# A change to a kernel

A Trainium2 kernel in raw Bass for eight cores. Each change is traced through the code before it is run; then its result is given, and at the end why.

## The inputs

From the reference program:

~~~python
D_MODEL = 1024
BATCH = 8
SEQ = 2048
DEPTH = 1
DEC_BATCH = 128
DEC_SEQ = 1
N_META = 16
CHUNK = 64
HA = 4
DKA = 128
DVA = 128
CONV_A = 4
C_A = 2 * HA * DKA + HA * DVA
HB = 4
DKB = 128
DVB = 256
GATE_RANK = 16
GLA_GATE_NORM = 16.0
D_FF = 2816
CONV_F = 3
EPS = 1e-6
PROJ_SIZES = [HA * DKA, HA * DKA, HA * DVA, HA * DVA, HA, HA,
              HB * DKB, HB * DKB, HB * DVB, HB * DVB, GATE_RANK, D_MODEL, D_MODEL]
D_IN = int(sum(PROJ_SIZES))
def setup_inputs(seed: int = 0) -> dict:
    key = jax.random.key(seed)
    ks = jax.random.split(key, 32)
    nrm = lambda k, s, sc: jax.random.normal(k, s, jnp.float32) * sc
    gain = lambda k, s: 1.0 + 0.01 * jax.random.normal(k, s, jnp.float32)
    dt = jnp.exp(jax.random.uniform(ks[10], (DEPTH, HA), jnp.float32) * (jnp.log(0.1) - jnp.log(1e-3)) + jnp.log(1e-3))
    return {
        'x_prompt': nrm(ks[0], (BATCH, SEQ, D_MODEL), 1.0),
        'x_sample': nrm(ks[1], (DEC_BATCH, DEC_SEQ, D_MODEL), 1.0),
        'state_delta': nrm(ks[2], (DEPTH, DEC_BATCH, HA, DKA, DVA), 0.1),
        'state_delta_conv': nrm(ks[3], (DEPTH, DEC_BATCH, CONV_A - 1, C_A), 1.0),
        'state_gla': nrm(ks[4], (DEPTH, DEC_BATCH, HB, DKB, DVB), 0.1),
        'state_ffn_conv': nrm(ks[5], (DEPTH, DEC_BATCH, CONV_F - 1, D_FF), 1.0),
        'meta_tokens': nrm(ks[6], (N_META, D_MODEL), 1.0),
        'norm_mix': gain(ks[7], (DEPTH, D_MODEL)),
        'w_in': nrm(ks[8], (DEPTH, D_MODEL, D_IN), D_MODEL ** -0.5),
        'w_conv_a': nrm(ks[9], (DEPTH, CONV_A, C_A), CONV_A ** -0.5),
        'a_log': jnp.log(jax.random.uniform(ks[11], (DEPTH, HA), jnp.float32, 1.0, 16.0)),
        'dt_bias': dt + jnp.log(-jnp.expm1(-dt)),
        'w_gk2': nrm(ks[12], (DEPTH, GATE_RANK, HB * DKB), GATE_RANK ** -0.5),
        'b_gk': nrm(ks[13], (DEPTH, HB * DKB), 0.1),
        'onorm_a': gain(ks[14], (DEPTH, DVA)),
        'onorm_b': gain(ks[15], (DEPTH, DVB)),
        'w_a_out': nrm(ks[16], (DEPTH, HA * DVA, D_MODEL), (HA * DVA) ** -0.5),
        'w_b_out': nrm(ks[17], (DEPTH, HB * DVB, D_MODEL), (HB * DVB) ** -0.5),
        'w_o': nrm(ks[18], (DEPTH, D_MODEL, D_MODEL), D_MODEL ** -0.5),
        'norm_ffn': gain(ks[19], (DEPTH, D_MODEL)),
        'w_ffn_in': nrm(ks[20], (DEPTH, D_MODEL, 2 * D_FF), D_MODEL ** -0.5),
        'w_conv_f': nrm(ks[21], (DEPTH, CONV_F, D_FF), CONV_F ** -0.5),
        'b_conv_f': nrm(ks[22], (DEPTH, D_FF), 0.01),
        'w_ffn_out': nrm(ks[23], (DEPTH, D_FF, D_MODEL), D_FF ** -0.5),
        'norm_final': gain(ks[24], (D_MODEL,)),
    }
~~~

## The kernel

This version passes the check below. Parts that the changes do not touch are left out, as marked.

~~~python
import numpy as np
import concourse.bass as bass
import concourse.mybir as mybir
from concourse.bass_utils import run_bass_kernel_spmd
from contextlib import ExitStack
F32 = mybir.dt.float32
BF16 = mybir.dt.bfloat16
AF = mybir.ActivationFunctionType
ALU = mybir.AluOpType
D = 1024
NPC = 2064
NT = 2080
DEC0 = 2064
TILES = [(0, 16)] + [(16 + 128 * i, 128) for i in range(16)] + [(2064, 16)]
SLABS = [(416 * s, 416) for s in range(5)]
QA, KA, VA, ZA, BA, AA, QB, KB, VB, RB, LRB, GA, GB, WEND = 0, 512, 1024, 1536, 2048, 2052, 2056, 2568, 3080, 4104, 5128, 5144, 6168, 7192
DFF = 2816
NF = 22
GRP = 6
# ... lines 20 to 68 left out
def build():
# ... lines 70 to 74 left out
    with st:
        sb = SbAlloc(nc)
        PB = [st.enter_context(nc.psum_tensor("pb%d" % b, [128, 512], F32)) for b in range(8)]
        stage_sems, n_sem = [], [0]
        def sem(name):
            n_sem[0] += 1
            stage_sems.append(nc.alloc_semaphore(name="%s_%d" % (name, n_sem[0])))
            return stage_sems[-1]
# ... lines 83 to 91 left out
        def mm(out, lhsT, rhs, first=True, last=True):
            return pe.matmul(out, lhsT=lhsT, rhs=rhs, start=first, stop=last)
        def tr(out, in_, ident):
            return pe.transpose(out, in_, ident)
        def af(out, in_, func, **kw):
            return act.activation(out=out, in_=in_, func=func, **kw)
        def tt(out, in0, in1, op):
            return dve.tensor_tensor(out=out, in0=in0, in1=in1, op=op)
        def ts(out, in0, s1, op0, s2=None, op1=None):
            if op1 is None:
                return dve.tensor_scalar(out=out, in0=in0, scalar1=s1, scalar2=None, op0=op0)
            return dve.tensor_scalar(out=out, in0=in0, scalar1=s1, scalar2=s2, op0=op0, op1=op1)
        def stt(out, in0, scalar, in1, op0, op1):
            return dve.scalar_tensor_tensor(out=out, in0=in0, scalar=scalar, in1=in1, op0=op0, op1=op1)
# ... lines 106 to 119 left out
        eps_col = sb("eps_col", [128, 4], F32)
# ... lines 121 to 250 left out
        wcount = [0, 0, 0]
        wnext = [0]
        def plan_jobs(parts):
            plan = []
            for n in parts:
                s = wnext[0] % 3
                wnext[0] += 1
                wcount[s] += 16 * n
                plan.append((s, wcount[s]))
            return plan
# ... lines 261 to 271 left out
        wsl = alloc_wsl()
# ... lines 273 to 280 left out
        wplan = plan_jobs([1, 1, 1, 1])
# ... lines 282 to 299 left out
        def pool_qkv():
# ... lines 301 to 305 left out
            for cc in range(12):
# ... lines 307 to 309 left out
                pool.tensor_copy(out=decpre[:, cc, :], in_=p[:, 3 + DEC0:3 + NT]).then_inc(g_pre, 1)
                if cc == 5:
                    pool.wait_ge(p_pre, 20)
                    pool.dma_start(out=wsl[wplan[3][0]][:, :, 0:8], in_=w_in_blk(BA, 8)).then_inc(wld[wplan[3][0]], 16)
        def pe_qkv():
# ... lines 315 to 322 left out
            def proj(cc):
                slot, target = wplan[cc // 4]
                pe.wait_ge(wld[slot], target)
# ... lines 326 to 346 left out
            slot, target = wplan[3]
            pe.wait_ge(wld[slot], target)
# ... lines 349 to 366 left out
        def act_qkv():
            for cc in range(12):
                act.wait_ge(p_prev, cc + 1)
                af(prevT[:, cc, :, :].rearrange("p a b -> p (a b)"), PB[4 + cc % 2][:, 0:48], AF.Copy).then_inc(a_prev, 1)
            def ev_pre(cc):
                for s, (c0, n) in enumerate(SLABS):
# ... lines 373 to 379 left out
                    af(pre[cc % 2][:, 3 + c0:3 + c0 + n], PB[idx % 4][:, 0:n], AF.Copy).then_inc(a_pre, 1)
            def silu(cc):
                act.wait_ge(d_cv, cc + 1)
                if cc >= 8:
                    af(qkv(cc, slice(0, NT)), cv[:, :], AF.Silu)
                    af(decq[:, cc, :], cv[:, DEC0:NT], AF.Silu).then_inc(a_sv, 1)
# ... lines 386 to 391 left out
                af(sq[cc % 2][:, :], sv[cc % 2][:, :], AF.Square).then_inc(a_sq2, 1)
# ... lines 393 to 395 left out
            for cc in range(12):
                if cc + 2 < 12:
                    ev_pre(cc + 2)
                if cc < 8:
                    for s, (c0, n) in enumerate(SLABS):
# ... lines 401 to 404 left out
                        af(rn[r % 2][:, 0:n], PB[4 + r % 2][:, 0:n], AF.Ln, bias=eps_col[:, 0:1]).then_inc(a_lns, 1)
                        act.wait_ge(a_lns, r + 1)
                        if cc < 4:
                            af(rn[r % 2][:, 0:n], rn[r % 2][:, 0:n], AF.Exp, scale=-0.5, bias=eps_col[:, 1:2]).then_inc(a_rn, 1)
                        else:
                            af(rn[r % 2][:, 0:n], rn[r % 2][:, 0:n], AF.Exp, scale=-0.5).then_inc(a_rn, 1)
                if cc + 1 < 12:
                    silu(cc + 1)
        def dve_qkv():
            def conv(cc):
                p = pre[cc % 2]
                dve.wait_ge(a_pre, 5 * cc + 5)
                if cc == 0:
                    dve.wait_ge(a_prev, 12)
                if cc >= 1:
                    dve.wait_ge(a_sv, cc)
                ts(cv[:, 0:NPC], p[:, 0:NPC], wcaT[:, cc, 0:1], ALU.mult)
                ts(cv[:, DEC0:NT], p[:, 3 + DEC0:3 + NT], wcaT[:, cc, 3:4], ALU.mult).then_inc(d_cvs, 1)
                for i in range(1, 4):
                    dve.wait_ge(d_cvs, 3 * cc + i)
                    stt(cv[:, 0:NPC], p[:, i:i + NPC], wcaT[:, cc, i:i + 1], cv[:, 0:NPC], ALU.mult, ALU.add)
                    j = stt(cv[:, DEC0:NT], prevT[:, cc, i - 1, :], wcaT[:, cc, i - 1:i], cv[:, DEC0:NT], ALU.mult, ALU.add)
                    j.then_inc(d_cvs if i < 3 else d_cv, 1)
            conv(0)
            for cc in range(12):
                if cc + 1 < 12:
                    conv(cc + 1)
                if cc < 8:
                    for s, (c0, n) in enumerate(SLABS):
                        r = 5 * cc + s
                        dve.wait_ge(a_rn, r + 1)
                        tt(qkv(cc, slice(c0, c0 + n)), sv[cc % 2][:, c0:c0 + n], rn[r % 2][:, 0:n], ALU.mult).then_inc(d_qk, 1)
                    tt(decq[:, cc, :], sv[cc % 2][:, DEC0:NT], rn[r % 2][:, DEC0 - c0:NT - c0], ALU.mult).then_inc(d_qk, 1)
# ... lines 438 to 476 left out
        g_zero, g_col, p_G, d_tm, a_Ds, d_A0, p_tA, a_B0, d_P0 = (sem(x) for x in "g_zero g_col p_G d_tm a_Ds d_A0 p_tA a_B0 d_P0".split())
        d_tm2, a_D2, p_XZ, a_A, d_B, p_Y, d_P = (sem(x) for x in "d_tm2 a_D2 p_XZ a_A d_B p_Y d_P".split())
        p_kv, a_vb, d_kd, a_kbg, d_qg, p_uw, a_u, d_wT, p_kq, d_atm = (sem(x) for x in "p_kv a_vb d_kd a_kbg d_qg p_uw a_u d_wT p_kq d_atm".split())
        p_wS, d_vn, p_kvo, d_S, a_Sbf, a_ss, a_ol, a_or, d_on, p_ot, a_oT = (sem(x) for x in "p_wS d_vn p_kvo d_S a_Sbf a_ss a_ol a_or d_on p_ot a_oT".split())
        ld_S = [sem("ld_S%d" % i) for i in range(2)]
        st_S = [sem("st_S%d" % i) for i in range(2)]
        p_ks, d_er, a_di, p_bc, a_dt, d_Sn, p_qs, a_od = (sem(x) for x in "p_ks d_er a_di p_bc a_dt d_Sn p_qs a_od".split())
# ... lines 484 to 494 left out
        def act_scalars():
# ... lines 496 to 498 left out
            af(V(32, 36), V(32, 36), AF.Exp).then_inc(s_act, 1)
            act.wait_ge(s_act, 2)
            af(V(32, 36), V(32, 36), AF.Ln, bias=eps_col[:, 2:3]).then_inc(s_act, 1)
            act.wait_ge(s_dve, 3)
            af(V(20, 24), V(12, 16), AF.Exp).then_inc(s_act, 1)
            af(V(24, 28), V(32, 36), AF.Exp).then_inc(s_act, 1)
            act.wait_ge(s_dve, 5)
            af(scd[0:16, 20:24], scd[0:16, 8:12], AF.Exp).then_inc(s_act, 1)
        def dve_scalars():
# ... lines 508 to 523 left out
            tt(V(32, 36), V(16, 20), V(12, 16), ALU.subtract).then_inc(s_dve, 1)
            dve.wait_ge(s_act, 5)
            tt(V(28, 32), V(0, 4), V(20, 24), ALU.mult).then_inc(s_dve, 1)
            dve.tensor_copy(out=scd[0:16, 0:12], in_=sca[0:16, 17, 0:12]).then_inc(s_dve, 1)
            dve.wait_ge(s_act, 6)
            tt(scd[0:16, 32:36], scd[0:16, 20:24], scd[0:16, 4:8], ALU.mult).then_inc(s_dve, 1)
# ... lines 530 to 538 left out
            tt(dvb[:, :, :], decq[:, 8:12, :], dbc[:, 128:192].rearrange("p (h b) -> p h b", h=4), ALU.mult).then_inc(s_dve, 1)
# ... lines 540 to 737 left out
        def act_Ds(ti):
# ... lines 739 to 742 left out
            af(Ds[0:n, :, 0:n], tm[0:n, :, 0:n], AF.Exp, scale=-1.0).then_inc(a_Ds, 1)
        def act_B0(ti):
# ... lines 745 to 748 left out
            af(B[0][0:n, :, 0:n], pbf(3).rearrange("p (h c) -> p h c", h=8)[0:n, 0:4, 0:n], AF.Copy).then_inc(a_B0, 1)
# ... lines 750 to 762 left out
        def act_A(ti, k):
# ... lines 764 to 770 left out
            af(A[(k + 1) % 2][0:n, :, 0:n], heads(2)[0:n, :, 0:n], AF.Copy).then_inc(a_A, 1)
# ... lines 772 to 787 left out
        def act_u(ti):
# ... lines 789 to 792 left out
            af(u[ti % 2][0:n, :, :], heads(4)[0:n, :, :], AF.Copy).then_inc(a_u, 1)
        def act_Sbf(ti, ci):
# ... lines 795 to 797 left out
            af(Sbf[:, :, :], S[:, :, :], AF.Copy).then_inc(a_Sbf, 1)
        def act_norm_o(ti):
# ... lines 800 to 808 left out
            af(t[0:n, 12:13], eps_col[0:n, 0:1], AF.Copy).then_inc(a_ss, 1)
            act.wait_ge(a_ss, ti + 1)
            af(t[0:n, 4:8], t[0:n, 0:4], AF.Ln, scale=1.0 / 128, bias=eps_col[0:n, 0:1]).then_inc(a_ol, 1)
            act.wait_ge(a_ol, ti + 1)
            af(t[0:n, 8:12], t[0:n, 4:8], AF.Exp, scale=-0.5).then_inc(a_or, 1)
        def act_oT(ti):
# ... lines 815 to 818 left out
            af(oaT[:, :, c0:c0 + n], pbf(6).rearrange("p (h c) -> p h c", h=8)[:, 0:4, 0:n], AF.Copy).then_inc(a_oT, 1)
        def act_dec(b, h, step):
            k = 4 * b + h
            if step == 0:
# ... lines 823 to 825 left out
                af(ddiag[:, :], ident_f[:, :], AF.Copy, scale=derr[:, k:k + 1]).then_inc(a_di, 1)
            elif step == 1:
# ... lines 828 to 830 left out
                af(dtmp[:, :], PB[7][:, 0:128], AF.Copy, scale=decq[:, 4 + h, b:b + 1]).then_inc(a_dt, 1)
            else:
                act.wait_ge(p_qs, k + 1)
                af(odec[:, h * 16 + b:h * 16 + b + 1], PB[7][:, 449:450], AF.Copy).then_inc(a_od, 1)
        def act_delta():
# ... lines 836 to 870 left out
            af(fin[:, 64:128], PB[7][:, 0:64], AF.Ln, scale=1.0 / 128, bias=eps_col[:, 0:1]).then_inc(a_df, 1)
            act.wait_ge(a_df, 1)
            af(fin[:, 64:128], fin[:, 64:128], AF.Exp, scale=-0.5).then_inc(a_df, 1)
# ... lines 874 to 895 left out
        def dve_P0(ti):
# ... lines 897 to 900 left out
            tt(P[0][0:n, :, 0:n], pbf(3).rearrange("p (h c) -> p h c", h=8)[0:n, 0:4, 0:n],
               ident_f[0:n, 0:n].unsqueeze(1).broadcast_to([n, 4, n]), ALU.add).then_inc(d_P0, 1)
# ... lines 903 to 907 left out
        def dve_P(ti, k):
# ... lines 909 to 911 left out
            tt(P[(k + 1) % 2][0:n, :, 0:n], heads(4)[0:n, :, 0:n], P[k % 2][0:n, :, 0:n], ALU.add).then_inc(d_P, 1)
# ... lines 913 to 921 left out
        def dve_qg(ti):
# ... lines 923 to 926 left out
            tt(qg[ti % 2][:, :, 0:n], oaT[:, :, c0:c0 + n], eG[:, :, 0:n], ALU.mult).then_inc(d_qg, 1)
        def dve_atm(ti):
            n = TILES[ti][1]
            dve.wait_ge(p_kq, ti + 1)
            tt(atm[ti % 2][0:n, :, 0:n], heads(1)[0:n, :, 0:n], Ds2[0:n, :, 0:n], ALU.mult).then_inc(d_atm, 1)
# ... lines 932 to 937 left out
        def dve_vn(ti, ci):
# ... lines 939 to 945 left out
            tt(vn[rs, :, :], u[ti % 2][rs, :, :], heads(5)[rs, :, :], ALU.subtract).then_inc(d_vn, 1)
        def dve_S(ti, ci):
# ... lines 948 to 951 left out
            for h in range(4):
                stt(S[:, h, :], S[:, h, :], col[ti % 2][:, ci, h:h + 1], heads(5)[:, h, :], ALU.mult, ALU.add).then_inc(d_S, 1)
# ... lines 954 to 961 left out
        def dve_dec(b, h, step):
            k = 4 * b + h
            s = b % 2
            if step == 0:
                dve.wait_ge(p_ks, k + 1)
                stt(derr[:, k:k + 1], PB[7][:, 448:449], dbc[:, 64 + h * 16 + b:65 + h * 16 + b], dvb[:, h, b:b + 1], ALU.mult, ALU.add).then_inc(d_er, 1)
            else:
# ... lines 969 to 971 left out
                stt(Sn[s][:, h, :], Sd[s][:, h, :], dbc[:, h * 16 + b:h * 16 + b + 1], dtmp[:, :], ALU.mult, ALU.add).then_inc(d_Sn, 1)
        def dve_delta():
# ... lines 974 to 1016 left out
            tt(fin[:, 0:64], odec[:, :], odec[:, :], ALU.mult).then_inc(d_df, 1)
            dve.wait_ge(a_df, 2)
            tt(odec[:, :], odec[:, :], fin[:, 64:128], ALU.mult).then_inc(d_df, 1)
            dve.wait_ge(d_df, 4)
            ts(oaT[:, :, DEC0:NT], odec[:, :].rearrange("p (h b) -> p h b", h=4), oncol[:, 0:1], ALU.mult).then_inc(d_df, 1)
# ... lines 1022 to 1031 left out
        wld, wcount, st_out, n_out = [sem("wld%d" % i) for i in range(3)], [0, 0, 0], sem("st_out"), [0]
# ... lines 1033 to 1040 left out
        wsl = alloc_wsl()
        wplan = plan_jobs([1] * 5)
# ... lines 1043 to 1051 left out
        def pool_bproj():
            pool.memset(lrbT[:, :], 1.0).then_inc(b_lr, 1)
            srcs = [w_in_blk(LRB, 16), w_in_blk(QB, 512), w_in_blk(KB, 512), w_in_blk(VB, 512), w_in_blk(VB + 512, 512)]
            for j, src in enumerate(srcs):
# ... lines 1056 to 1058 left out
                pool.dma_start(out=wsl[s][:, :, 0:(16 if j == 0 else 512)], in_=src).then_inc(wld[s], 16)
# ... lines 1060 to 1062 left out
        def pe_bproj():
            for idx in range(NU):
# ... lines 1065 to 1069 left out
                for kc in range(8):
                    if idx < 45:
                        c0, n = SLABS[idx % 5]
                        ncol = 16 if j == 0 else 128
                        w0 = 0 if j == 0 else ((idx - 5) // 5 % 4) * 128
# ... lines 1075 to 1128 left out
        b_sel, b_zero, b_pd, b_ad, b_dd = (sem(x) for x in "b_sel b_zero b_pd b_ad b_dd".split())
        b_z, b_ez, b_lt, b_sf, b_eE, b_eB, b_kh, b_qt, b_at, b_atm = (sem(x) for x in "b_z b_ez b_lt b_sf b_eE b_eB b_kh b_qt b_at b_atm".split())
        b_kvo, b_S, b_Sbb, b_ss, b_ol, b_or, b_on, b_ot, b_oTa, b_oTd = (sem(x) for x in "b_kvo b_S b_Sbb b_ss b_ol b_or b_on b_ot b_oTa b_oTd".split())
        ld_G, st_G = [sem("ld_G%d" % i) for i in range(2)], [sem("st_G%d" % i) for i in range(2)]
        b_vb, b_tm, b_Sn, b_qs, b_od = (sem(x) for x in "b_vb b_tm b_Sn b_qs b_od".split())
# ... lines 1134 to 1192 left out
        def pe_oTb(ti):
# ... lines 1194 to 1196 left out
            for h in range(4):
                for half in range(2):
                    o0 = (h // 2) * 512 + half * 128
                    i = tr(pbf(6 + h % 2)[:, o0:o0 + n], onb[0:n, h, half * 128:(half + 1) * 128], ident_b[0:n, 0:n])
# ... lines 1201 to 1206 left out
        def pe_decq(b, h):
            k = 4 * b + h
            pe.wait_ge(b_Sn, k + 1)
            for half in range(2):
                i = mm(PB[3][:, 256 + half:257 + half], Sgn[b % 2][:, h, half * 128:(half + 1) * 128], decqb[:, h, b:b + 1])
            i.then_inc(b_qs, 1)
        def pe_gla():
            for h in range(4):
                i = mm(PB[0][:, h * 16:(h + 1) * 16], wgk[0:17, h * 128:(h + 1) * 128], lrbT[0:17, DEC0:NT])
# ... lines 1216 to 1243 left out
            for h in range(4):
                for half in range(2):
                    c = (2 * h + half) * 16
                    i = mm(PB[0][:, h * 16:(h + 1) * 16], ones_f[:, :], gtmp[:, c:c + 16], half == 0, half == 1)
            i.then_inc(b_pd, 1)
        def act_lt(ti):
# ... lines 1250 to 1253 left out
            af(ltok[0:n, :], PB[0][0:n, 0:512], AF.Exp, scale=-1.0).then_inc(b_ez, 1)
            act.wait_ge(b_ez, ti + 1)
            af(ltok[0:n, :], ltok[0:n, :], AF.Ln, bias=eps_col[0:n, 2:3]).then_inc(b_lt, 1)
        def act_sums(ti):
# ... lines 1258 to 1264 left out
            af(eE[0:n, :], PB[0][0:n, 0:512], AF.Exp).then_inc(b_eE, 1)
            af(eB[:, :, 0:n], heads(2)[:, :, 0:n], AF.Exp, bias=eps_col[:, 1:2])
            af(eNB[:, :, 0:n], heads(2)[:, :, 0:n], AF.Exp, scale=-1.0)
            af(colb[ti % 2][:, :], heads(2)[:, :, n - 1], AF.Exp).then_inc(b_eB, 1)
        def act_Sbb(ti):
            act.wait_ge(b_S, ti + 1)
            act.wait_ge(b_kvo, ti + 1)
            af(Sbb[:, :, :], Sb[:, :, :], AF.Copy).then_inc(b_Sbb, 1)
        def act_norm_ob(ti):
# ... lines 1274 to 1280 left out
            for h in range(4):
                af(jkb[0:n, h, :], PB[4 + h // 2][0:n, (h % 2) * 256:(h % 2) * 256 + 256], AF.Square, accum_out=t[0:n, h:h + 1])
            af(t[0:n, 12:13], eps_col[0:n, 0:1], AF.Copy).then_inc(b_ss, 1)
            act.wait_ge(b_ss, ti + 1)
            af(t[0:n, 4:8], t[0:n, 0:4], AF.Ln, scale=1.0 / 256, bias=eps_col[0:n, 0:1]).then_inc(b_ol, 1)
            act.wait_ge(b_ol, ti + 1)
            af(t[0:n, 8:12], t[0:n, 4:8], AF.Exp, scale=-0.5).then_inc(b_or, 1)
# ... lines 1288 to 1291 left out
        def act_oTb(ti):
            c0, n = TILES[ti]
            act.wait_ge(b_ot, ti + 1)
            af(ob_half(1, c0, n), ot_bank(1, n), AF.Copy).then_inc(b_oTa, 1)
        def act_decv(b, h):
# ... lines 1297 to 1300 left out
            af(gtmp[:, :], PB[3][:, 0:256], AF.Copy, scale=decqb[:, 4 + h, b:b + 1]).then_inc(b_tm, 1)
        def act_decq(b, h):
            k = 4 * b + h
            act.wait_ge(b_qs, k + 1)
            af(odecb[:, 2 * h:2 * h + 2, b], PB[3][:, 256:258], AF.Copy).then_inc(b_od, 1)
        def act_gla():
            act.wait_ge(b_pd, 1)
            af(gdec[:, :], PB[0][:, 0:64], AF.Exp, scale=-1.0).then_inc(b_ad, 1)
            act.wait_ge(b_ad, 1)
            af(gdec[:, :], gdec[:, :], AF.Ln, bias=eps_col[:, 2:3]).then_inc(b_ad, 1)
            act.wait_ge(b_ad, 2)
            af(gdec[:, :], gdec[:, :], AF.Exp, scale=-1.0 / 16.0).then_inc(b_ad, 1)
# ... lines 1313 to 1338 left out
            af(gtmp[:, 128:192], PB[0][:, 0:64], AF.Ln, scale=1.0 / 256, bias=eps_col[:, 0:1]).then_inc(b_ad, 1)
            act.wait_ge(b_ad, 4)
            af(gtmp[:, 128:192], gtmp[:, 128:192], AF.Exp, scale=-0.5).then_inc(b_ad, 1)
        def dve_S_b(ti):
# ... lines 1343 to 1346 left out
            for h in range(4):
                i = stt(Sb[:, h, :], Sb[:, h, :], colb[ti % 2][:, h:h + 1], PB[6 + h % 2][:, (h // 2) * 256:(h // 2) * 256 + 256], ALU.mult, ALU.add)
            i.then_inc(b_S, 1)
        def dve_khat(ti):
# ... lines 1351 to 1354 left out
            tt(khat[ti % 2][0:n, :], pbf(1)[0:n, 0:512], eE[0:n, :], ALU.mult).then_inc(b_kh, 1)
        def dve_qt(ti):
# ... lines 1357 to 1362 left out
            tt(kt[:, :, 0:n], obT[:, 4:8, c0:c0 + n], eNB[:, :, 0:n], ALU.mult)
            tt(qt[ti % 2][:, :, 0:n], obT[:, 0:4, c0:c0 + n], eB[:, :, 0:n], ALU.mult).then_inc(b_qt, 1)
        def dve_gat(ti):
# ... lines 1366 to 1369 left out
            tt(gat[ti % 2][0:n, :, 0:n], heads(2)[0:n, :, 0:n],
               cn["c_m01"][0:n, 0:n].unsqueeze(1).broadcast_to([n, 4, n]), ALU.mult).then_inc(b_atm, 1)
        def dve_onb(ti):
# ... lines 1373 to 1376 left out
            for h in range(4):
                i = stt(onb[0:n, h, :], PB[4 + h // 2][0:n, (h % 2) * 256:(h % 2) * 256 + 256], gsc[0:n, ti % 2, 8 + h:9 + h], onB_bc[0:n, :], ALU.mult, ALU.mult)
# ... lines 1379 to 1383 left out
        def dve_decS(b, h):
# ... lines 1385 to 1393 left out
            stt(Sgn[s][:, h, :], Sg[s][:, h, :], gdec[:, h * 16 + b:h * 16 + b + 1], gtmp[:, :], ALU.mult, ALU.add).then_inc(b_Sn, 1)
        def dve_gla():
# ... lines 1396 to 1423 left out
            tt(gtmp[:, 0:128], of, of, ALU.mult).then_inc(b_dd, 1)
            dve.wait_ge(b_ad, 5)
            for h in range(4):
                for half in range(2):
                    i = stt(obT[:, 2 * h + half, DEC0:NT], odecb[:, 2 * h + half, :], oncol[:, 1 + half:2 + half],
# ... lines 1429 to 1439 left out
        wld, wcount, st_out, n_out = [sem("wld%d" % i) for i in range(3)], [0, 0, 0], sem("st_out"), [0]
        sb.top = m_gla
        wsl = alloc_wsl()
        wplan = plan_jobs([1] * 3)
        gs = [sb("gs%d" % i, [128, 512], BF16) for i in range(2)]
        c_p, c_a, c_d = sem("c_p"), sem("c_a"), sem("c_d")
        def gate_dst(idx):
            cc, (c0, n) = idx // 5, SLABS[idx % 5]
            return oaT[:, cc, c0:c0 + n] if cc < 4 else obT[:, cc - 4, c0:c0 + n]
        def pool_gate():
            for j, c in enumerate((ZA, RB, RB + 512)):
                pool.dma_start(out=wsl[wplan[j][0]][:, :, :], in_=w_in_blk(c, 512)).then_inc(wld[wplan[j][0]], 16)
        def pe_gate():
            for idx in range(60):
                cc, (c0, n) = idx // 5, SLABS[idx % 5]
                s, target = wplan[cc // 4]
# ... lines 1456 to 1459 left out
                for kc in range(8):
                    i = mm(PB[idx % 4][:, 0:n], wsl[s][:, kc, (cc % 4) * 128:(cc % 4 + 1) * 128], hT[:, kc, c0:c0 + n], kc == 0, kc == 7)
                i.then_inc(c_p, 1)
        def act_gate():
            for idx in range(60):
                n = SLABS[idx % 5][1]
# ... lines 1466 to 1469 left out
        def dve_gate():
            for idx in range(60):
                n = SLABS[idx % 5][1]
                dve.wait_ge(c_a, idx + 1)
                tt(gate_dst(idx), gate_dst(idx), gs[idx % 2][:, 0:n], ALU.mult).then_inc(c_d, 1)
# ... lines 1475 to 1480 left out
        mixT = sb("mixT", [128, 8, NT], BF16)
# ... lines 1482 to 1489 left out
        units = [(oc, c0, n) for oc in range(8) for (c0, n) in SLABS]
        def pool_mix():
# ... lines 1492 to 1495 left out
            for u, (oc, c0, n) in enumerate(units):
                sA, sB, m1 = sgm[u % 2]
                pool.wait_ge(m_d, 2 * u + 2)
                pool.tensor_tensor(out=mixT[:, oc, c0:c0 + n], in0=m1[:, 0:n], in1=sB[:, 0:n], op=ALU.add).then_inc(m_g, 1)
        def pe_mix():
            for u, (oc, c0, n) in enumerate(units):
                b0 = 4 * (u % 2)
                ocs = slice(oc * 128, (oc + 1) * 128)
                for k, (w, src, nk) in enumerate(((wa, oaT, 4), (wga, hT, 8), (wb, obT, 8), (wgb, hT, 8))):
# ... lines 1505 to 1514 left out
        def act_mix():
            for u, (oc, c0, n) in enumerate(units):
# ... lines 1517 to 1524 left out
        def dve_mix():
            for u, (oc, c0, n) in enumerate(units):
# ... lines 1527 to 1531 left out
                tt(m1[:, 0:n], PB[b0][:, 0:n], sA[:, 0:n], ALU.mult).then_inc(m_d, 1)
                dve.wait_ge(m_a, 2 * u + 2)
                tt(sB[:, 0:n], PB[b0 + 2][:, 0:n], sB[:, 0:n], ALU.mult).then_inc(m_d, 1)
# ... lines 1535 to 1540 left out
        x1 = sb("x1", [128, 18, D], F32)
# ... lines 1542 to 1548 left out
        def sp_out():
            for ti in range(18):
                sp.dma_start(out=x1[0:TILES[ti][1], ti, :], in_=tile_src(ti)).then_inc(ld_x, 16)
        def pe_out():
            pe.wait_ge(ld_o, 16)
            for u in range(36):
                ti, half = u // 2, u % 2
# ... lines 1556 to 1558 left out
                for kc in range(8):
                    i = mm(PB[u % 8][0:n, 0:512], mixT[:, kc, c0:c0 + n], wo[:, kc, half * 512:(half + 1) * 512], kc == 0, kc == 7)
                i.then_inc(o_p, 1)
        def dve_out():
            dve.wait_ge(ld_x, 16 * 18)
            for u in range(36):
                ti, half = u // 2, u % 2
                n = TILES[ti][1]
                xs_ = x1[0:n, ti, half * 512:(half + 1) * 512]
                dve.wait_ge(o_p, u + 1)
                tt(xs_, xs_, PB[u % 8][0:n, 0:512], ALU.add).then_inc(o_d, 1)
# ... lines 1570 to 1575 left out
        h2T = sb("h2T", [128, 8, NT], BF16)
        m_h2 = sb.top
        nf_bc = sb("nf_bc", [128, D], F32)
        norm_stage( h2T, nf_bc, I["norm_ffn"][0:1, :].partition_broadcast(128),
                   lambda ti: x1[0:TILES[ti][1], ti, :], None)
        nc.all_engine_barrier()
        sb.top = m_h2
        wcfT = sb("wcfT", [128, NF, 4], F32)
        prevF = sb("prevF", [128, NF, 2, 16], F32)
        lastF = sb("lastF", [128, NF, 2], F32)
        decF = sb("decF", [128, NF, 16], F32)
        m_ffn = sb.top
        wcf_sb = sb("wcf_sb", [4, DFF], F32)
        sfc_sb = sb("sfc_sb", [16, 2, DFF], F32)
        ld_f, f_pw, f_pp, f_ap, f_dw = (sem(x) for x in "ld_f f_pw f_pp f_ap f_dw".split())
        def sp_fprep():
            sp.dma_start(out=wcf_sb[0:3, :], in_=I["w_conv_f"][:, :]).then_inc(ld_f, 16)
            sp.dma_start(out=wcf_sb[3:4, :], in_=I["b_conv_f"][0:1, :]).then_inc(ld_f, 16)
            sp.dma_start(out=sfc_sb[:, :, :], in_=I["sfc"][:, :, :]).then_inc(ld_f, 16)
            sp.wait_ge(ld_f, 48)
            store(sp, O["nfc_s"][:, 0, :], sfc_sb[:, 1, :])
        def pe_fprep():
            pe.wait_ge(ld_f, 48)
            for fc in range(NF):
                i = tr(PB[0][:, fc * 4:fc * 4 + 4], wcf_sb[0:4, fc * 128:(fc + 1) * 128], ident_f[0:4, 0:4])
            i.then_inc(f_pw, 1)
            for fc in range(NF):
                if fc >= 2:
                    pe.wait_ge(f_ap, fc - 1)
                for r in range(2):
                    i = tr(PB[1 + fc % 2][:, r * 16:r * 16 + 16], sfc_sb[0:16, r, fc * 128:(fc + 1) * 128], ident_f[0:16, 0:16])
                i.then_inc(f_pp, 1)
        def act_fprep():
            for fc in range(NF):
                act.wait_ge(f_pp, fc + 1)
                af(prevF[:, fc, :, :].rearrange("p a b -> p (a b)"), PB[1 + fc % 2][:, 0:32], AF.Copy).then_inc(f_ap, 1)
        def dve_fprep():
            dve.wait_ge(f_pw, 1)
            dve.tensor_copy(out=wcfT[:, :, :].rearrange("p a b -> p (a b)"), in_=PB[0][:, 0:NF * 4]).then_inc(f_dw, 1)
        sp_fprep()
        pe_fprep()
        act_fprep()
        dve_fprep()
        sp.wait_ge(st_out, n_out[0])
        nc.all_engine_barrier()
        sb.top = m_ffn
        wsl = alloc_wsl()
        preF = [sb("preF%d" % i, [128, 2 + NT], F32) for i in range(2)]
        cvf = sb("cvf", [128, NT], F32)
        gu = [sb("gu%d" % i, [128, NT], BF16) for i in range(2)]
# ... lines 1626 to 1784 stand in the diff
            stt(preF[ti % 2][0:n, 0:D], x1[0:n, ti, :], fst[0:n, ti, 2:3], nfin[0:n, :], ALU.mult, ALU.mult).then_inc(f_y, 1)
        def sp_ffn():
            sp.dma_start(out=nfin[:, :], in_=I["norm_final"][0:1, :].partition_broadcast(128)).then_inc(ld_nf, 16)
            for ti in range(1, 18):
                n = TILES[ti][1]
                sp.wait_ge(f_y, ti)
                dst = O["y_s"][:, :] if ti == 17 else O["y_p"][128 * (ti - 1):128 * ti, :]
                sp.dma_start(out=dst, in_=preF[ti % 2][0:n, 0:D]).then_inc(st_y[ti % 2], 16)
        sp_ffn()
        pool_ffn()
        pe_ffn()
        act_ffn()
        dve_ffn()
        sp.wait_ge(st_y[1], 16 * 9)
        sp.wait_ge(st_y[0], 16 * 8)
        nc.all_engine_barrier()
        sb.top = m_ffn
        fo = sb("fo", [16, DFF], F32)
        fo2 = sb("fo2", [2, DFF], F32)
        t_p, t_a, t_d = sem("t_p"), sem("t_a"), sem("t_d")
        def pe_tail():
            for fc in range(NF):
                bk = 4 + 2 * (fc % 2)
                if fc >= 2:
                    pe.wait_ge(t_d, fc - 1)
                    pe.wait_ge(t_a, fc - 1)
                tr(PB[bk][0:16, 0:128], decF[:, fc, :], ident_f[:, :])
                tr(PB[bk + 1][0:2, 0:128], lastF[:, fc, :], ident_f[:, :]).then_inc(t_p, 1)
        def dve_tail():
            for fc in range(NF):
                dve.wait_ge(t_p, fc + 1)
                dve.tensor_copy(out=fo[0:16, fc * 128:(fc + 1) * 128], in_=PB[4 + 2 * (fc % 2)][0:16, 0:128]).then_inc(t_d, 1)
        def act_tail():
            for fc in range(NF):
                act.wait_ge(t_p, fc + 1)
                af(fo2[0:2, fc * 128:(fc + 1) * 128], PB[5 + 2 * (fc % 2)][0:2, 0:128], AF.Copy).then_inc(t_a, 1)
        def sp_tail():
            sp.wait_ge(t_d, NF)
            store(sp, O["nfc_s"][:, 1, :], fo[0:16, :])
            sp.wait_ge(t_a, NF)
# ... lines 1825 to 1833 left out
def _core_inputs(inp, c):
    f = lambda a: np.ascontiguousarray(a, dtype=np.float32)
    m = {
# ... lines 1837 to 1844 left out
        "norm_final": f(inp["norm_final"]).reshape(1, D),
    }
    return m
def kernel(**inp):
# ... lines 1849 to 1853 left out
    for c in range(8):
        m = _core_inputs(inp, c)
        m.update(cst)
        in_maps.append(m)
# ... lines 1858 to 1871 left out
~~~

## The check

Each version is built for the chip and then run in the instruction-level simulator with its race detector on. The run must end, and the outputs must be finite and agree with the reference within bounds. A version can fail by a data race, a semaphore race, a deadlock, NaN or inf, wrong values, a read of memory that it has not written, or a refusal by the build. The simulator fills memory that was never written with NaN and refuses most reads of bytes that still belong to an earlier tile.

## Change 1, to the kernel above

~~~diff
--- before.py
+++ after.py
@@ -1626,159 +1626,170 @@
         aT = sb("aT", [128, GRP, NT], BF16)
         fst = sb("fst", [128, 18, 4], F32)
         nfin = sb("nfin", [128, D], F32)
-        jobs = []
-        for g0 in range(0, NF, GRP):
-            gn = min(GRP, NF - g0)
-            jobs += [("pair", p, g0) for p in range(g0 // 2, (g0 + gn) // 2)]
-            jobs += [("down", g0, gn, 0), ("down", g0, gn, 1)]
-        wplan = plan_jobs([2 if jb[0] == "pair" else 1 for jb in jobs])
         ld_nf = sem("ld_nf")
         f_mm, f_pre, f_gu, f_aT, f_x1 = (sem(x) for x in "f_mm f_pre f_gu f_aT f_x1".split())
-        f_cs, f_cv, f_g, f_set = (sem(x) for x in "f_cs f_cv f_g f_set".split())
+        f_cs, f_cv, f_set = (sem(x) for x in "f_cs f_cv f_set".split())
         f_sq, f_ln, f_rs, f_y = (sem(x) for x in "f_sq f_ln f_rs f_y".split())
         st_y = [sem("st_y%d" % i) for i in range(2)]
-        groups = []
+        seq = []
+        for fc in range(NF):
+            if fc == 0:
+                seq += [("u", 0), ("u", 1)]
+            seq.append(("g", fc))
+            if fc + 2 < NF:
+                seq.append(("u", fc + 2))
+            if (fc + 1) % GRP == 0 or fc == NF - 1:
+                g0 = fc // GRP * GRP
+                seq += [("d", g0, fc + 1 - g0, 0), ("d", g0, fc + 1 - g0, 1)]
+        jobs, job_of, groups, last_use = [], {}, [], {}
         n_x1 = 0
+        for it in seq:
+            key = it if it[0] == "d" else ("p", it[1] // 2)
+            if key not in job_of:
+                job_of[key] = len(jobs)
+                jobs.append(key)
+            for s in range(18 if it[0] == "d" else 5):
+                if it[0] == "d":
+                    n_x1 += 1
+                    groups.append((job_of[key], it, s, f_x1, n_x1))
+                else:
+                    groups.append((job_of[key], it, s, f_pre if it[0] == "u" else f_aT, 5 * it[1] + s + 1))
+            last_use[job_of[key]] = len(groups)
+        at = {(g[1], g[2]): i for i, g in enumerate(groups)}
+        NB = 8
+        wplan, free_at = [], [0, 0, 0]
+        before = []
         for ji, jb in enumerate(jobs):
-            if jb[0] == "pair":
-                for kind in "ug":
-                    for jj in range(2):
-                        fc = 2 * jb[1] + jj
-                        for s in range(5):
-                            groups.append((ji, kind, fc, s, f_pre if kind == "u" else f_aT, 5 * fc + s + 1))
-            else:
-                for ti in range(18):
-                    n_x1 += 1
-                    groups.append((ji, "d", jb, ti, f_x1, n_x1))
-        order_of = {(g[1], g[2], g[3]): i for i, g in enumerate(groups)}
-        done_at = {g[0]: i + 1 for i, g in enumerate(groups)}
-        down_job = {jb[1]: ji for ji, jb in enumerate(jobs) if jb[0] == "down" and jb[3] == 1}
+            s = free_at.index(min(free_at))
+            before.append(free_at[s])
+            free_at[s] = last_use[ji]
+            wcount[s] += 32 if jb[0] == "p" else 16
+            wplan.append((s, wcount[s]))
         def w_ffn_blk(c0, ncol):
             return I["w_ffn_in"][:, c0:c0 + ncol].rearrange("(k p) n -> p k n", p=128)
         def pool_ffn():
             for i in range(2):
                 j = pool.memset(preF[i][:, 0:2], 0.0)
             j.then_inc(f_set, 1)
-            def load(ji):
-                jb = jobs[ji]
+            for ji, jb in enumerate(jobs):
                 s = wplan[ji][0]
-                if ji >= 3:
-                    pool.wait_ge(f_mm, done_at[ji - 3])
-                if jb[0] == "pair":
+                if before[ji]:
+                    pool.wait_ge(f_mm, before[ji])
+                if jb[0] == "p":
                     pool.dma_start(out=wsl[s][:, :, 0:256], in_=w_ffn_blk(256 * jb[1], 256)).then_inc(wld[s], 16)
                     pool.dma_start(out=wsl[s][:, :, 256:512], in_=w_ffn_blk(DFF + 256 * jb[1], 256)).then_inc(wld[s], 16)
                 else:
                     _, g0, gn, half = jb
                     src = I["w_ffn_out"][g0 * 128:(g0 + gn) * 128, half * 512:(half + 1) * 512].rearrange("(k p) n -> p k n", p=128)
                     pool.dma_start(out=wsl[s][:, 0:gn, :], in_=src).then_inc(wld[s], 16)
-            load(0)
-            load(1)
-            for ji, jb in enumerate(jobs):
-                if ji + 2 < len(jobs):
-                    load(ji + 2)
-                if jb[0] == "pair":
-                    for jj in range(2):
-                        fc = 2 * jb[1] + jj
-                        pool.wait_ge(f_pre, 5 * fc + 5)
-                        pool.tensor_copy(out=lastF[:, fc, :], in_=preF[fc % 2][:, NPC:2 + NPC])
-                        pool.tensor_copy(out=decF[:, fc, :], in_=preF[fc % 2][:, 2 + DEC0:2 + NT]).then_inc(f_g, 1)
         def pe_ffn():
-            for i, (ji, kind, what, s, rel, val) in enumerate(groups):
+            for i, (ji, it, s, rel, val) in enumerate(groups):
                 slot, target = wplan[ji]
-                new = i == 0 or groups[i - 1][0] != ji
-                if new:
+                if s == 0:
                     pe.wait_ge(wld[slot], target)
-                if i >= 4:
-                    pe.wait_ge(groups[i - 4][4], groups[i - 4][5])
-                if kind == "d":
-                    _, g0, gn, half = what
+                if i >= NB:
+                    pe.wait_ge(groups[i - NB][3], groups[i - NB][4])
+                if it[0] == "d":
+                    _, g0, gn, half = it
                     c0, n = TILES[s]
-                    if new and half == 0:
+                    if s == 0 and half == 0:
                         pe.wait_ge(f_aT, 5 * (g0 + gn))
                     for k in range(gn):
-                        j = mm(PB[i % 4][0:n, 0:512], aT[:, k, c0:c0 + n], wsl[slot][:, k, :], k == 0, k == gn - 1)
+                        j = mm(PB[i % NB][0:n, 0:512], aT[:, k, c0:c0 + n], wsl[slot][:, k, :], k == 0, k == gn - 1)
                 else:
                     c0, n = SLABS[s]
-                    w0 = (what % 2) * 128 + (256 if kind == "g" else 0)
+                    w0 = (it[1] % 2) * 128 + (256 if it[0] == "g" else 0)
                     for k in range(8):
-                        j = mm(PB[i % 4][:, 0:n], wsl[slot][:, k, w0:w0 + 128], h2T[:, k, c0:c0 + n], k == 0, k == 7)
+                        j = mm(PB[i % NB][:, 0:n], wsl[slot][:, k, w0:w0 + 128], h2T[:, k, c0:c0 + n], k == 0, k == 7)
                 j.then_inc(f_mm, 1)
         def act_ffn():
-            for ji, jb in enumerate(jobs):
-                if jb[0] == "pair":
-                    for jj in range(2):
-                        fc = 2 * jb[1] + jj
-                        if fc < 2:
-                            act.wait_ge(f_set, 1)
-                        else:
-                            act.wait_ge(f_cv, fc - 1)
-                            act.wait_ge(f_g, fc - 1)
-                        for s, (c0, n) in enumerate(SLABS):
-                            i = order_of[("u", fc, s)]
-                            act.wait_ge(f_mm, i + 1)
-                            af(preF[fc % 2][:, 2 + c0:2 + c0 + n], PB[i % 4][:, 0:n], AF.Copy).then_inc(f_pre, 1)
-                    for jj in range(2):
-                        fc = 2 * jb[1] + jj
-                        act.wait_ge(f_cv, fc + 1)
-                        if fc >= 2:
-                            act.wait_ge(f_aT, 5 * (fc - 1))
-                        af(gu[fc % 2][:, :], cvf[:, :], AF.Gelu_apprx_tanh).then_inc(f_gu, 1)
-                elif ji == len(jobs) - 1:
-                    for ti in range(1, 18):
-                        n = TILES[ti][1]
-                        act.wait_ge(f_x1, n_x1 - 17 + ti)
-                        if ti > 1:
-                            act.wait_ge(f_sq, ti - 1)
-                        else:
-                            act.wait_ge(f_gu, NF)
-                        af(cvf[0:n, 0:D], x1[0:n, ti, :], AF.Square, accum_out=fst[0:n, ti, 0:1])
-                        af(fst[0:n, ti, 3:4], eps_col[0:n, 0:1], AF.Copy).then_inc(f_sq, 1)
-                        act.wait_ge(f_sq, ti)
-                        af(fst[0:n, ti, 1:2], fst[0:n, ti, 0:1], AF.Ln, scale=1.0 / D, bias=eps_col[0:n, 0:1]).then_inc(f_ln, 1)
-                        act.wait_ge(f_ln, ti)
-                        af(fst[0:n, ti, 2:3], fst[0:n, ti, 1:2], AF.Exp, scale=-0.5).then_inc(f_rs, 1)
+            def evict_u(fc):
+                if fc < 2:
+                    act.wait_ge(f_set, 1)
+                else:
+                    act.wait_ge(f_cv, fc - 1)
+                for s, (c0, n) in enumerate(SLABS):
+                    i = at[(("u", fc), s)]
+                    act.wait_ge(f_mm, i + 1)
+                    if s == 4:
+                        af(lastF[:, fc, :], PB[i % NB][:, NPC - 2 - c0:NPC - c0], AF.Copy)
+                        af(decF[:, fc, :], PB[i % NB][:, DEC0 - c0:NT - c0], AF.Copy)
+                    af(preF[fc % 2][:, 2 + c0:2 + c0 + n], PB[i % NB][:, 0:n], AF.Copy).then_inc(f_pre, 1)
+            for it in seq:
+                if it[0] == "u":
+                    evict_u(it[1])
+                    fc = it[1] - 1
+                elif it == ("g", NF - 2):
+                    fc = NF - 1
+                else:
+                    continue
+                if fc < 0:
+                    continue
+                act.wait_ge(f_cv, fc + 1)
+                if fc >= 2:
+                    act.wait_ge(f_aT, 5 * (fc - 1))
+                af(gu[fc % 2][:, :], cvf[:, :], AF.Gelu_apprx_tanh).then_inc(f_gu, 1)
+            for ti in range(1, 18):
+                n = TILES[ti][1]
+                act.wait_ge(f_x1, n_x1 - 17 + ti)
+                if ti > 1:
+                    act.wait_ge(f_sq, ti - 1)
+                else:
+                    act.wait_ge(f_gu, NF)
+                af(cvf[0:n, 0:D], x1[0:n, ti, :], AF.Square, accum_out=fst[0:n, ti, 0:1])
+                af(fst[0:n, ti, 3:4], eps_col[0:n, 0:1], AF.Copy).then_inc(f_sq, 1)
+                act.wait_ge(f_sq, ti)
+                af(fst[0:n, ti, 1:2], fst[0:n, ti, 0:1], AF.Ln, scale=1.0 / D, bias=eps_col[0:n, 0:1]).then_inc(f_ln, 1)
+                act.wait_ge(f_ln, ti)
+                af(fst[0:n, ti, 2:3], fst[0:n, ti, 1:2], AF.Exp, scale=-0.5).then_inc(f_rs, 1)
         def dve_ffn():
-            for ji, jb in enumerate(jobs):
-                if jb[0] == "pair":
-                    _, p, g0 = jb
-                    for jj in range(2):
-                        fc = 2 * p + jj
-                        pr = preF[fc % 2]
-                        dve.wait_ge(f_pre, 5 * fc + 5)
-                        if fc:
-                            dve.wait_ge(f_gu, fc)
-                        ts(cvf[:, 0:NPC], pr[:, 0:NPC], wcfT[:, fc, 0:1], ALU.mult, wcfT[:, fc, 3:4], ALU.add)
-                        ts(cvf[:, DEC0:NT], pr[:, 2 + DEC0:2 + NT], wcfT[:, fc, 2:3], ALU.mult, wcfT[:, fc, 3:4], ALU.add).then_inc(f_cs, 1)
-                        for i in range(1, 3):
-                            dve.wait_ge(f_cs, 2 * fc + i)
-                            stt(cvf[:, 0:NPC], pr[:, i:i + NPC], wcfT[:, fc, i:i + 1], cvf[:, 0:NPC], ALU.mult, ALU.add)
-                            j = stt(cvf[:, DEC0:NT], prevF[:, fc, i - 1, :], wcfT[:, fc, i - 1:i], cvf[:, DEC0:NT], ALU.mult, ALU.add)
-                            j.then_inc(f_cs if i < 2 else f_cv, 1)
-                        dve.wait_ge(f_gu, fc + 1)
-                        if fc == g0 and g0:
-                            dve.wait_ge(f_mm, done_at[down_job[g0 - GRP]])
-                        for s, (c0, n) in enumerate(SLABS):
-                            i = order_of[("g", fc, s)]
-                            dve.wait_ge(f_mm, i + 1)
-                            tt(aT[:, fc - g0, c0:c0 + n], gu[fc % 2][:, c0:c0 + n], PB[i % 4][:, 0:n], ALU.mult).then_inc(f_aT, 1)
-                    continue
-                half = jb[3]
-                last = ji == len(jobs) - 1
+            def conv(fc):
+                pr = preF[fc % 2]
+                dve.wait_ge(f_pre, 5 * fc + 5)
+                if fc:
+                    dve.wait_ge(f_gu, fc)
+                ts(cvf[:, 0:NPC], pr[:, 0:NPC], wcfT[:, fc, 0:1], ALU.mult, wcfT[:, fc, 3:4], ALU.add)
+                ts(cvf[:, DEC0:NT], pr[:, 2 + DEC0:2 + NT], wcfT[:, fc, 2:3], ALU.mult, wcfT[:, fc, 3:4], ALU.add).then_inc(f_cs, 1)
+                for i in range(1, 3):
+                    dve.wait_ge(f_cs, 2 * fc + i)
+                    stt(cvf[:, 0:NPC], pr[:, i:i + NPC], wcfT[:, fc, i:i + 1], cvf[:, 0:NPC], ALU.mult, ALU.add)
+                    j = stt(cvf[:, DEC0:NT], prevF[:, fc, i - 1, :], wcfT[:, fc, i - 1:i], cvf[:, DEC0:NT], ALU.mult, ALU.add)
+                    j.then_inc(f_cs if i < 2 else f_cv, 1)
+            def gate(fc):
+                dve.wait_ge(f_gu, fc + 1)
+                if fc % GRP == 0 and fc:
+                    dve.wait_ge(f_mm, last_use[job_of[("d", fc - GRP, GRP, 1)]])
+                for s, (c0, n) in enumerate(SLABS):
+                    i = at[(("g", fc), s)]
+                    dve.wait_ge(f_mm, i + 1)
+                    tt(aT[:, fc % GRP, c0:c0 + n], gu[fc % 2][:, c0:c0 + n], PB[i % NB][:, 0:n], ALU.mult).then_inc(f_aT, 1)
+            def down(it):
+                _, g0, gn, half = it
+                last = g0 + gn == NF and half == 1
                 for ti in range(18):
                     n = TILES[ti][1]
-                    i = order_of[("d", jb, ti)]
+                    i = at[(it, ti)]
                     xs_ = x1[0:n, ti, half * 512:(half + 1) * 512]
                     dve.wait_ge(f_mm, i + 1)
-                    tt(xs_, xs_, PB[i % 4][0:n, 0:512], ALU.add).then_inc(f_x1, 1)
+                    tt(xs_, xs_, PB[i % NB][0:n, 0:512], ALU.add).then_inc(f_x1, 1)
                     if last and ti >= 2:
                         dve_final(ti - 1)
                 if last:
                     dve_final(17)
+            conv(0)
+            for it in seq:
+                if it[0] == "g":
+                    gate(it[1])
+                    if it[1] + 1 == NF - 1:
+                        conv(NF - 1)
+                elif it[0] == "u" and it[1] >= 2:
+                    conv(it[1] - 1)
+                elif it[0] == "d":
+                    down(it)
         def dve_final(ti):
             n = TILES[ti][1]
             if ti == 1:
                 dve.wait_ge(ld_nf, 16)
-                dve.wait_ge(f_g, NF)
             dve.wait_ge(f_rs, ti)
             if ti >= 3:
                 dve.wait_ge(st_y[ti % 2], 16 * ((ti - 1) // 2))
~~~

### Trace

Step 1. The hunks in order.
- Planning: `plan_jobs` and `f_g` go. A list `seq` interleaves u, g and d items. `jobs`, `groups`, `last_use` and `at` come from it, `NB = 8` replaces 4 banks, and weight slots are chosen by earliest `last_use`. Touches `wplan`, `wcount`, `wld`, `wsl`.
- `pool_ffn`: after the memsets, loads only, gated by `before[ji]`; the copies into `lastF` and `decF` leave.
- `pe_ffn`: bank `i % NB`, release wait on `i - NB`, `wld` wait at `s == 0`.
- `act_ffn`: `evict_u` also writes `lastF`, `decF` from PSUM; gelu is reordered.
- `dve_ffn`: split into `conv`, `gate`, `down`, walked in `seq` order.
- `dve_final`: drops the `f_g` wait.

Step 2. The sequence. It begins u0, u1, g0, u2, g1, u3, g2, u4, g3, u5, g4, u6, g5, u7, d(0,6,0), d(0,6,1), g6, u8. Group numbers: u0 0-4, u1 5-9, g0 10-14, u2 15-19, g1 20-24, u3 25-29, g2 30-34, u4 35-39, g3 40-44, u5 45-49, g4 50-54, u6 55-59, g5 60-64, u7 65-69, the d items 70-87 and 88-105, g6 106. At the end: g19 308-312, u21 313-317, g20 318-322, g21 323-327, d 328-345 and 346-363. So `f_mm` ends at 364 and `n_x1` at 8 * 18 = 144. Release values `5 * it[1] + s + 1` grow in the order in which ACT and DVE serve their items.

Step 3. Can a slot be refilled while still being read? p0, p1 and p2 take slots 0, 1, 2 with `before` 0. p3 takes slot 0 with `before` 25 (end of g1). d(0,·,0) takes slot 1 after 45, d(0,·,1) slot 2 after 65, p4 slot 1 after 88, p5 slot 2 after 106, p6 slot 0 after 121. A middle case: d(6,·,0) takes slot 1 after 141 and d(6,·,1) slot 2 after 161. The last: p10 slot 1 after 280, d(18,4,0) slot 2 after 298, d(18,4,1) slot 0 after 313. Each value is the last group using that slot, and `pool.wait_ge(f_mm, before[ji])` precedes the load. The Trainium skill's TensorE page says that matmuls complete in program order, so that count covers all earlier readers.

Step 4. Can a load wait for something behind it? First uses are p3 at 55, d at 70 and 88, p4 at 112, p5 at 131, p6 at 151, p10 at 303, the last d items at 328 and 346; each lies past its `before`. Pool now waits on nothing but `f_mm`, and the values rise, so no load is stuck behind a later need.

Step 5. `wld` counts. A pair issues two DMAs of 16 and `wcount[s] += 32`; a down issues one and adds 16. PE waits for the cumulative total, so it never acts on a partial sum. Is the repeated wait at g1 open to p3's increments? That wait comes at group 20, and p3's load needs `f_mm` 25, which is later. `wcount` is the list that `plan_jobs` would have incremented, so the base agrees.

Step 6. PSUM banks. Group i waits for `groups[i - NB][3]` to reach `[4]`: 8 waits for `f_pre` 1, 18 waits for g0's first gate (`f_aT` 1), 70 waits for group 62, 363 for 355. Every previous reader of bank i % 8 is finished first, and `groups` tuples are (job, it, s, sem, value), so indices 3 and 4 are right. Banks 4-7 belong to no other printed user here; the tail uses them after a barrier.

Step 7. The new ACT reads. For s = 4, c0 = 1664, so `NPC - 2 - c0:NPC - c0` is 398:400 and `DEC0 - c0:NT - c0` is 400:416 of 416 columns. The removed copies read `preF` columns 2064:2066 and 2066:2082, with offset 2, meaning tokens 2062-2063 and 2064-2079: the same. Shapes [128,2] and [128,16] match and are fp32. ScalarE may read PSUM. Does the bank's release cover these two reads? The increment sits on the third instruction, `preF`, and the skill's PSUM page says ScalarE's queue is strict FIFO, so the earlier two are finished.

Step 8. Who needs `f_g` now? Pool's reads of `preF` are gone, so `evict_u(fc)` needs only conv fc-2, given by `act.wait_ge(f_cv, fc - 1)`. `dve_final` overwrites `preF` after conv(21), which `gate(21)` passes through `f_gu` 22. The tail's reads of `lastF` and `decF` follow `f_pre`, which DVE waits on, and then the barrier. No printed line still names `f_g`. The memset columns 0:2 reach conv through `f_set`, then `f_pre`.

Step 9. `cvf`, `gu`, `aT`. conv(fc) waits `f_gu` fc, so gelu fc-1 has read `cvf`; gelu waits `f_cv` fc+1. gelu into `gu[fc % 2]` waits `f_aT` 5*(fc-1), the whole of gate fc-2. gate(6) waits `f_mm` 106, gate(12) 202, gate(18) 298, all keys with GRP = 6 that exist. PE's d waits `f_aT` 30 and finally 110.

Step 10. Deadlock, first trips. ACT runs evict 0, evict 1, gelu 0, evict 2, gelu 1, evict 3, gelu 2. DVE runs conv 0, gate 0, conv 1, gate 1, conv 2, gate 2. Gate 0 needs `f_mm` 15; group 14 waits for group 6, an evict. Evict 2 needs groups 15-19, whose waits reach group 11, gate 0. Conv 1 needs `f_pre` 10 and `f_gu` 1. Gate 1 needs gelu 1, behind evict 2. Evict 3 needs groups 25-29, waiting for up to group 21, in gate 1, whose inputs are ready. All proceed.

Step 11. Deadlock, middle and end. At u7, ACT does evict 7 and gelu 6, which needs conv 6; DVE does gate 5, conv 6, then both downs. Group 70 needs `f_aT` 30, available before the downs. Evict 8 needs group 112, whose wait on 104 is a down in DVE's path. At the end ACT does evict 21, gelu 20, then gelu 21 on `("g", NF - 2)`; DVE does conv 20, gate 20, conv 21, gate 21. Gelu 21 needs `f_cv` 22, and conv 21 needs `f_gu` 21 from gelu 20: a line, not a ring. Each fc gets one conv and one gelu.

Step 12. `x1` and the final norm. Adds to one `x1` tile from successive d items are ordered through `f_x1`, PE's bank wait and `f_mm`. ACT's first wait is 144 - 17 + 1 = 128, which is tile 1 of the last item (126 before it, tile 0 is 127). That holds, and `f_gu` 22 frees `cvf`.

Step 13. Weighing. No fault was met. The riskiest new access is ACT's read of `lastF` and `decF` columns out of the slab-4 bank, closed by the `f_pre` increment on the following `preF` copy. What remains is the unprinted lines. The forecast is that this version passes.

Verdict before the run: it passes the check (chance of passing: 94 in 100).

### Result

The version passed the check. It also gave the right result on a Trainium2 chip.

## Why change 1 passed

A near version deadlocked:

~~~text
DeadlockException: Deadlock detected!
simulate(): machine quiescent with 5 timeline(s) still parked — deadlock:
  Core 0: ACT is stuck at I-19243 (EventSemaphore, just before kernel.py:97): f_g_180 (Sem142) is 0 and must be >= 1. Nothing found on this core adds to it under that name.
  Core 0: PE is stuck at I-16486 (EventSemaphore, just before kernel.py:93): f_pre_174 (Sem136) is 14 and must be >= 15. ACT I-19244 (Activation, kernel.py:97) would add 1, but comes 1 instruction after I-19243, where ACT is stuck; 95 more instructions would add to it.
[cut]
~~~

From that version to this one:

~~~diff
--- before.py
+++ after.py
@@ -1629,5 +1629,5 @@
         ld_nf = sem("ld_nf")
         f_mm, f_pre, f_gu, f_aT, f_x1 = (sem(x) for x in "f_mm f_pre f_gu f_aT f_x1".split())
-        f_cs, f_cv, f_g, f_set = (sem(x) for x in "f_cs f_cv f_g f_set".split())
+        f_cs, f_cv, f_set = (sem(x) for x in "f_cs f_cv f_set".split())
         f_sq, f_ln, f_rs, f_y = (sem(x) for x in "f_sq f_ln f_rs f_y".split())
         st_y = [sem("st_y%d" % i) for i in range(2)]
@@ -1657,6 +1657,13 @@
             last_use[job_of[key]] = len(groups)
         at = {(g[1], g[2]): i for i, g in enumerate(groups)}
-        wplan = plan_jobs([2 if jb[0] == "p" else 1 for jb in jobs])
         NB = 8
+        wplan, free_at = [], [0, 0, 0]
+        before = []
+        for ji, jb in enumerate(jobs):
+            s = free_at.index(min(free_at))
+            before.append(free_at[s])
+            free_at[s] = last_use[ji]
+            wcount[s] += 32 if jb[0] == "p" else 16
+            wplan.append((s, wcount[s]))
         def w_ffn_blk(c0, ncol):
             return I["w_ffn_in"][:, c0:c0 + ncol].rearrange("(k p) n -> p k n", p=128)
@@ -1667,6 +1674,6 @@
             for ji, jb in enumerate(jobs):
                 s = wplan[ji][0]
-                if ji >= 3:
-                    pool.wait_ge(f_mm, last_use[ji - 3])
+                if before[ji]:
+                    pool.wait_ge(f_mm, before[ji])
                 if jb[0] == "p":
                     pool.dma_start(out=wsl[s][:, :, 0:256], in_=w_ffn_blk(256 * jb[1], 256)).then_inc(wld[s], 16)
@@ -1705,6 +1712,7 @@
                     i = at[(("u", fc), s)]
                     act.wait_ge(f_mm, i + 1)
-                    if fc >= 2 and s == 4:
-                        act.wait_ge(f_g, fc - 1)
+                    if s == 4:
+                        af(lastF[:, fc, :], PB[i % NB][:, NPC - 2 - c0:NPC - c0], AF.Copy)
+                        af(decF[:, fc, :], PB[i % NB][:, DEC0 - c0:NT - c0], AF.Copy)
                     af(preF[fc % 2][:, 2 + c0:2 + c0 + n], PB[i % NB][:, 0:n], AF.Copy).then_inc(f_pre, 1)
             for it in seq:
@@ -1783,5 +1791,4 @@
             if ti == 1:
                 dve.wait_ge(ld_nf, 16)
-                dve.wait_ge(f_g, NF)
             dve.wait_ge(f_rs, ti)
             if ti >= 3:
~~~

The weak spot was the `preF` hand-over. In the kernel before the change, Pool copied the decode and last columns out of `preF` and raised `f_g`, and ACT waited for it before overwriting the buffer. Removing the Pool copies had to take every `f_g` wait along. Here `evict_u` writes `lastF` and `decF` itself, straight from the slab-4 bank (columns 398:400 and 400:416 of 416). Until the final norm reuses `preF`, only the convolution then reads it, and `act.wait_ge(f_cv, fc - 1)` covers that. No printed line still waits on `f_g`.

The near version kept `act.wait_ge(f_g, fc - 1)` at `fc >= 2 and s == 4`. Its message says `f_g_180` is 0, must be >= 1, and that nothing found adds to it. That is fc = 2. ACT stopped with `f_pre` at 5 + 5 + 4 = 14. PE needed 15, which is u2's slab 4 (group 19), before reusing that bank at group 27. The rule comes from the code and message: a wait whose increments have all been removed never ends. The near version's `dve.wait_ge(f_g, NF)` would have blocked too (not run that far). The message does not name its round-robin slot plan, which by the code would have deadlocked too (not run that far): Pool would load p4 into p3's slot only after `f_mm` 121, while PE needs p4 at group 111; the slot choice by earliest `last_use` removes that. The skill page's in-order TensorE completion makes the `f_mm` refill counts sound.

The trace in hindsight. Step 8 decided it, by asking who still needs `f_g`; step 7 checked the replacing reads. One false number: step 4 says "p4 at 112", but u8 starts at group 111, still past its `before` of 88. The other group numbers, slot plan and release values recount correctly. Step 7 infers "the earlier two are finished" from a strict FIFO queue; the page states FIFO, while completion of the two earlier reads is an inference. The simulator pass and the correct chip result show no harm, though neither proves that rule. Steps 10 and 11's deadlock walk is borne out by the finished run.

To carry over. When work on one engine is removed and its result is produced elsewhere, list every wait on the semaphore it raised, and check that each wait goes too or gains a new increment, and that the buffer's remaining readers are still waited for.
